# A change to a kernel

A Trainium2 kernel in Tile. Each change is traced through the code before it is run; then its result is given, and at the end why.

## The inputs

From the reference program:

~~~python
D_MODEL = 1024
BATCH = 1
SEQ = 512
DEPTH = 2
A_HEADS = 4
A_HEAD_DIM = 64
A_WIDTH = A_HEADS * 2 * A_HEAD_DIM
Q_BLOCK = 128
B_WIDTH = 512
B_GROUPS = 4
B_GROUP_DIM = B_WIDTH // B_GROUPS
B_CHUNK = 128
C_HEADS = 8
C_HEAD_DIM = 64
C_WIDTH = C_HEADS * C_HEAD_DIM
C_PATTERNS = ((128, 1), (512, 4), (2048, 16))
C_BLOCK = 128
N_BRANCH = 3
BRANCH_WIDTH = 512
IN_COLS = 4 * A_WIDTH + 3 * B_WIDTH + 4 * C_WIDTH + N_BRANCH * D_MODEL
ROPE_THETA = 500000.0
ROPE_FRAC = 4
EPS = 1e-6
kernel_name = 'hybrid_diffattn_sgu_dilated_gated_merge'
_drawn_inputs = setup_inputs
def setup_inputs(seed: int = 0) -> dict:
    key = jax.random.key(seed)
    ks = jax.random.split(key, 16)
    f32 = jnp.float32
    x = jax.random.normal(ks[0], (BATCH, SEQ, D_MODEL), f32)
    positions = jnp.broadcast_to(jnp.arange(SEQ, dtype=jnp.int32)[None, :], (BATCH, SEQ))
    norm_g = 1.0 + 0.05 * jax.random.normal(ks[1], (DEPTH, D_MODEL), f32)
    w_in = jax.random.normal(ks[2], (DEPTH, D_MODEL, IN_COLS), f32) * D_MODEL ** -0.5
    lam_q1 = 0.1 * jax.random.normal(ks[3], (DEPTH, A_HEAD_DIM), f32)
    lam_k1 = 0.1 * jax.random.normal(ks[4], (DEPTH, A_HEAD_DIM), f32)
    lam_q2 = 0.1 * jax.random.normal(ks[5], (DEPTH, A_HEAD_DIM), f32)
    lam_k2 = 0.1 * jax.random.normal(ks[6], (DEPTH, A_HEAD_DIM), f32)
    subln_g = 1.0 + 0.05 * jax.random.normal(ks[7], (DEPTH, 2 * A_HEAD_DIM), f32)
    sgu_ln_g = 1.0 + 0.05 * jax.random.normal(ks[8], (DEPTH, B_WIDTH), f32)
    sgu_ln_b = 0.02 * jax.random.normal(ks[9], (DEPTH, B_WIDTH), f32)
    sgu_w = jax.random.normal(ks[10], (DEPTH, B_GROUPS, B_CHUNK, B_CHUNK), f32) * B_CHUNK ** -0.5
    sgu_b = 1.0 + 0.1 * jax.random.normal(ks[11], (DEPTH, B_GROUPS, B_CHUNK), f32)
    w_branch = jax.random.normal(ks[12], (DEPTH, N_BRANCH, BRANCH_WIDTH, D_MODEL), f32) * BRANCH_WIDTH ** -0.5
    w_out = jax.random.normal(ks[13], (DEPTH, D_MODEL, D_MODEL), f32) * (2.0 * D_MODEL) ** -0.5
    final_g = 1.0 + 0.05 * jax.random.normal(ks[14], (D_MODEL,), f32)
    return {'x': x, 'positions': positions, 'norm_g': norm_g, 'w_in': w_in,
            'lam_q1': lam_q1, 'lam_k1': lam_k1, 'lam_q2': lam_q2, 'lam_k2': lam_k2,
            'subln_g': subln_g, 'sgu_ln_g': sgu_ln_g, 'sgu_ln_b': sgu_ln_b,
            'sgu_w': sgu_w, 'sgu_b': sgu_b, 'w_branch': w_branch, 'w_out': w_out,
            'final_g': final_g}
def setup_inputs(seed=0):
    import zlib
    import numpy as np
    out = dict(_drawn_inputs(seed))
    spreads = {}
    factors = {'lam_q1': 2.984,
     'lam_k1': 3.338,
     'lam_q2': 3.522,
     'subln_g': 4.694,
     'sgu_ln_g': 8.0,
     'sgu_ln_b': 28.677,
     'sgu_b': 2.706}
    for name, (base, spread) in spreads.items():
        noise = np.random.default_rng([zlib.crc32(name.encode()), seed]).standard_normal(out[name].shape)
        drawn = base * np.exp(spread * noise) if base else spread * noise
        out[name] = __import__('jax').numpy.asarray(drawn.astype(out[name].dtype))
    for name, factor in factors.items():
        out[name] = (out[name] * factor).astype(out[name].dtype)
    return out
~~~

## The kernel

This version passes the check below. Parts that the changes do not touch are left out, as marked.

~~~python
import math
from functools import partial
from contextlib import ExitStack, contextmanager
import concourse.bass as bass
import concourse.tile as tile
from concourse import mybir
from concourse._compat import with_exitstack
from concourse.masks import make_identity
F32 = mybir.dt.float32
F32R = mybir.dt.float32r
BF16 = mybir.dt.bfloat16
I32 = mybir.dt.int32
AF = mybir.ActivationFunctionType
ALU = mybir.AluOpType
AX = mybir.AxisListType
PSUM = bass.MemoryType.PSUM
P = 128
D = 1024
S = 512
DEPTH = 2
KC = D // P
EPS = 1e-6
BIG = 3.0e38
GELU_C = math.sqrt(2.0 / math.pi)
C_AQ, C_AK, C_AV, C_AZ = 0, 512, 1024, 1536
C_U, C_VB, C_BZ = 2048, 2560, 3072
C_CQ, C_CK, C_CV, C_CZ = 3584, 4096, 4608, 5120
C_GL = 5632
BR_A, BR_B, BR_C = 0, 1, 2
RAWB = 2
PRIO = 300
LOMOD = 5
FIRST_G = 32
FILLS = 25
STEPS = ((0, 1), (2,), (3,))
PAIRS = (("q", 0, "k", 0), ("z", 0, "q", 1), ("k", 1, "z", 1), ("q", 2, "k", 2), ("z", 2, "q", 3), ("k", 3, "z", 3))
NEEDS = ((0,), (1, 2), (3,), (4, 5))
NEEDS_Z = (1, 2, 4, 5)
EIGHT = {("pp", br, i) for br in (BR_A, BR_C) for i in range(6) if (br, i) != (BR_C, 5)}
EIGHT |= {("bz2", 0), ("bz2", 2), ("gl2", BR_B, 0)}
def plan():
    start = [("vb",), ("val", BR_A), ("val", BR_C), ("pp", BR_A, 0)]
    a = [("pp", BR_A, 1), ("pp", BR_A, 2), ("u2", 0)] + [("pp", BR_A, i) for i in range(3, 6)]
    a += [("u2", 2), ("vbg", 0), ("bz2", 0), ("vbg", 1), ("pp", BR_C, 0), ("vbg", 2)]
    c = [("pp", BR_C, 1), ("vbg", 3), ("pp", BR_C, 2), ("vbn",)] + [("pp", BR_C, i) for i in range(3, 6)] + [("bz2", 2)]
    gl = [("gl2", n, d) for d in (0, 2, 4, 6) for n in (BR_B, BR_A, BR_C)]
    pb = [("pb", n, d) for d in (0, 2, 4, 6) for n in (BR_B, BR_A, BR_C)]
    end = gl[:1] + [("after", "C"), ("sgu",)] + gl[1:2]
    for i in range(12):
        end += [pb[i], ("pb", pb[i][1], pb[i][2] + 1)] + gl[i + 2 : i + 3]
    return start + a + [("after", "A")] + c + end + [("out",)]
COLS = {BR_A: (C_AQ, C_AK, C_AV, C_AZ), BR_C: (C_CQ, C_CK, C_CV, C_CZ)}
def pair_units(it, a, b):
    return [("T", a), ("T", b)] if it in EIGHT else [("S", a, b)]
# ... lines 55 to 75 left out
GROUPS = [u for it in plan() for u in item_units(it)]
UNITS = [u for g in GROUPS for u in ([("T", g[1]), ("T", g[2])] if g[0] == "S" else [g])]
NU = len(UNITS)
NSLOT = 6
@with_exitstack
def hybrid_kernel(ctx: ExitStack, tc, xT, posr, wpack, tabs, cvec, pvec, rvec, lamv, sguw, outT):
    nc = tc.nc
    V, A, G, T = nc.vector, nc.scalar, nc.gpsimd, nc.tensor
    SE = (G, V, G, G)
    def pool(name, bufs=1, **kw):
        return ctx.enter_context(tc.tile_pool(name=name, bufs=bufs, **kw))
    const = pool("const")
    wp = pool("wp")
    per = pool("per")
    att = pool("att")
    tmp = pool("tmp")
    sm = pool("sm", bufs=4)
    dr = pool("dr", space=bass.MemoryType.DRAM)
    pj_p = pool("pj", bufs=2, space=PSUM)
    s_p = pool("s", bufs=1, space=PSUM)
    to_p = pool("to", bufs=4, space=PSUM)
    def t2k(tag, bufs=2, dt=F32, name=None):
        return tmp.tile([P, S], dt, tag=tag, bufs=bufs, name=name or tag)
    def t4k(tag, bufs, dt=F32, name=None):
        return att.tile([P, 2, S], dt, tag=tag, bufs=bufs, name=name or tag)
    def ps_pj():
        return pj_p.tile([P, S], F32, tag="pj", name="ps_pj")
    def ps_s():
        return s_p.tile([P, 2, S], F32, tag="s", name="ps_s")
    def ps_to():
        return to_p.tile([P, S], F32, tag="to", name="ps_to")
    raws, slots = {}, []
    newest = [None, None]
    @contextmanager
    def behind_weights():
        with tc.issue_after(newest[0]), tc.issue_after(newest[1]):
            yield
    made, used, loaded, split_up = [0], [0], [0], [0]
    def load():
        while loaded[0] < min(split_up[0] + RAWB, NU * DEPTH):
            raws[loaded[0]] = raw = wp.tile([P, 1024], F32, tag="raw", bufs=RAWB, name="raw")
            nc.sync.dma_start(out=raw, in_=wpack[loaded[0]])
            loaded[0] += 1
    def load_half(u, i):
        if i == 0:
            raws[u] = wp.tile([P, 1024], F32, tag="raw", bufs=RAWB, name="raw")
            loaded[0] += 1
        nc.sync.dma_start(out=raws[u][:, i * S : i * S + S], in_=wpack[u, :, i * S : i * S + S])
    def slot(src, dst=None):
        if dst is None:
            made[0] += 1
            hi = wp.tile([P, S], F32R, tag="whi", bufs=NSLOT, name="whi")
            lo = wp.tile([P, S], F32R, tag="wlo", bufs=NSLOT, name="wlo")
# ... lines 129 to 176 left out
    def ahead(n=NSLOT):
        while made[0] - used[0] < n:
            if next(wgen, 0) == 0:
                return
    def take(n):
        while len(slots) < n:
            next(wgen)
        out = slots[:n]
        del slots[:n]
        return out
    def spent(n):
        used[0] += n
        ahead()
    one = const.tile([P, 1], F32, name="one")
    V.memset(one, 1.0)
    A.activation(out=one, in_=one, func=AF.Copy)
    pv = const.tile([P, 42], F32, name="pv")
# ... lines 194 to 197 left out
    cv = const.tile([P, 12], F32, name="cv")
    posi = const.tile([P, 32], I32, name="posi")
    tab = const.tile([P, 2, S], F32, name="tab")
    xh = per.tile([P, KC, S], F32R, name="xh")
    xl = per.tile([P, KC, S], F32R, name="xl")
    mh = per.tile([P, 4, 4, 256], F32R, name="mh")
    ml = per.tile([P, 4, 4, 256], F32R, name="ml")
    class X:
        def __init__(self, first=False):
            self.first = first
            self.h = att.tile([P, KC, S], F32R, tag="vs", name="xuh")
            self.l = []
            self.f = []
            self.ss = t2k("ob", name="ssum")
            self.sq = {}
        def raw(self, kc):
            if kc % 2 == 0:
                self.f.append(t4k(("pth", "ptl")[kc // 4], 3, name="xf"))
            return self.f[kc // 2][:, kc % 2, :]
        def take(self, kc, l):
            xf = self.f[kc // 2][:, kc % 2, :]
            if kc % 2 == 0:
                self.l.append(t4k(("kh", "q")[kc // 4], 2, F32R, name="xul"))
            xl_ = self.l[kc // 2][:, kc % 2, :]
            A.activation(out=self.h[:, kc, :], in_=xf, func=AF.Copy, scale=ng[:, l, kc : kc + 1])
            V.scalar_tensor_tensor(
                out=xl_, in0=xf, scalar=ng[:, l, kc : kc + 1], in1=self.h[:, kc, :].bitcast(F32), op0=ALU.mult,
                op1=ALU.subtract,
            )
            self.square(kc)
        def square(self, kc, c=slice(0, S), part=False):
            xf = self.f[kc // 2][:, kc % 2, c]
            if kc == 0:
                A.activation(out=self.ss[:, c], in_=xf, func=AF.Square)
            else:
                sq = t2k("t1", name="sq")
                A.activation(out=sq[:, c], in_=xf, func=AF.Square)
                if part and kc >= KC - 2:
                    self.sq[kc] = sq
                    return
                (V if kc == KC - 1 or self.first or c.start else G).tensor_tensor(out=self.ss[:, c], in0=self.ss[:, c], in1=sq[:, c], op=ALU.add)
        def pair(self, kc):
            return self.h[:, kc, :], self.l[kc // 2][:, kc % 2, :]
    x0 = X(True)
# ... lines 242 to 245 left out
    ident = const.tile([P, P], F32, name="ident")
    make_identity(nc, ident)
    ones = const.tile([P, P], F32, name="ones")
    V.memset(ones, 1.0)
    mhalf = const.tile([P, 4], F32, name="mhalf")
    V.memset(mhalf, -0.5)
    cosr = const.tile([P, S], F32, name="cosr")
    sinr = const.tile([P, S], F32, name="sinr")
    neglam = const.tile([P, DEPTH], F32, name="neglam")
    sg = const.tile([P, DEPTH], F32, name="sg")
    def tables():
# ... lines 257 to 261 left out
        hl = sm.tile([P, 2, 32], F32R, tag="r32", bufs=1, name="r32r")
# ... lines 263 to 265 left out
        V.tensor_copy(out=ang, in_=posi)
        V.tensor_scalar(out=ang, in0=ang, scalar1=cv[:, 0:1], scalar2=None, op0=ALU.mult)
        V.tensor_copy(out=hl[:, 0, :], in_=ang)
        V.tensor_tensor(out=hl[:, 1, :], in0=ang, in1=hl[:, 0, :].bitcast(F32), op=ALU.subtract)
        def frac(t, k, mg):
            G.tensor_scalar(out=k, in0=t, scalar1=mg, scalar2=mg, op0=ALU.add, op1=ALU.subtract)
            G.tensor_tensor(out=t, in0=t, in1=k, op=ALU.subtract)
# ... lines 273 to 279 left out
        V.tensor_reduce(out=turns, in_=t.rearrange("p (i c) -> p c i", i=10), axis=AX.X, op=ALU.add)
        frac(turns, kk, M0)
        A.activation(out=sn, in_=turns, func=AF.Sin, scale=2.0 * math.pi)
        G.tensor_scalar(out=nsn, in0=sn, scalar1=-1.0, scalar2=None, op0=ALU.mult)
        V.scalar_tensor_tensor(out=m, in0=turns, scalar=-1.0, in1=turns, op0=ALU.mult, op1=ALU.max)
        A.activation(out=cs, in_=m, func=AF.Sin, scale=-2.0 * math.pi, bias=cv[:, 1:2])
        trig = dr.tile([3, 8, S], F32, name="trig")
# ... lines 287 to 292 left out
    def lambdas():
# ... lines 294 to 299 left out
        le = const.tile([P, DEPTH * 2], F32, name="le")
# ... lines 301 to 304 left out
        A.activation(out=le, in_=le, func=AF.Exp)
# ... lines 306 to 319 left out
    def rms_sum(sqs):
        n = sqs[0].shape[-1] // P
        ps2 = ps_s()
# ... lines 323 to 325 left out
        sums = [ps2[:, b % 2 if n == 2 else 0, b : b + 1] for b in range(n)]
# ... lines 327 to 330 left out
        ro = sm.tile([P, 4], F32, tag="ro", name="ro")[:, :n]
        for o, p in [(ro, ps2[:, 0, :n])] if n == 4 else [(ro[:, b : b + 1], sums[b]) for b in range(n)]:
            V.tensor_scalar(out=o, in0=p, scalar1=1.0 / D, scalar2=EPS, op0=ALU.mult, op1=ALU.add)
        rp = sm.tile([P, 4], F32, tag="rp", bufs=2, name="rp")[:, :n]
        G.tensor_tensor(out=rp, in0=ro, in1=mhalf[:, :n], op=ALU.pow)
        return rp
    def rms_spread(rp):
        n = rp.shape[-1]
        dg = t2k("ob", name="dg")[:, : n * P]
        V.tensor_tensor(
            out=dg.rearrange("p (b j) -> p b j", b=n), in0=ident.unsqueeze(1).to_broadcast([P, n, P]),
            in1=rp.unsqueeze(2).to_broadcast([P, n, P]), op=ALU.mult,
        )
        bc = ps_s()[:, 1, : n * P]
        T.matmul(bc, lhsT=ones, rhs=dg, start=True, stop=True)
        return bc
    def mm3(ps, wh, wl, mh, ml, first, last):
        T.matmul(ps, lhsT=wh, rhs=mh, start=first, stop=False)
        T.matmul(ps, lhsT=wh, rhs=ml, start=False, stop=False)
        T.matmul(ps, lhsT=wl, rhs=mh, start=False, stop=last)
    def split(dst_h, dst_l, src, e=V):
        A.activation(out=dst_h, in_=src, func=AF.Copy)
        e.tensor_tensor(out=dst_l, in0=src, in1=dst_h.bitcast(F32), op=ALU.subtract)
    def proj_T(ps, src):
        for i, (wh, wl) in enumerate(take(2)):
            wh, wl = (w.rearrange("p (k c) -> p k c", k=4) for w in (wh, wl))
            for k in range(4):
                kc = 4 * i + k
                mm3(ps, wh[:, k, :], wl[:, k, :], *src(kc), kc == 0, kc == KC - 1)
                if k == 3:
                    spent(1)
                yield 0.65
    def proj_M(banks, src, at):
        for k2 in range(4):
            for i, (wh, wl) in enumerate(take(2)):
                kc = 2 * k2 + i
                mh_, ml_ = src(kc)
                for tb in range(4):
                    ts = slice(tb * P, (tb + 1) * P)
                    T.matmul(banks[tb], lhsT=mh_[:, ts], rhs=wh, start=kc == 0, stop=False)
                    T.matmul(banks[tb], lhsT=ml_[:, ts], rhs=wh, start=False, stop=False)
                    T.matmul(banks[tb], lhsT=mh_[:, ts], rhs=wl, start=False, stop=kc == KC - 1)
                    if tb == 3:
                        spent(1)
                    yield 0.65
                if kc in at:
                    at[kc]()
    def xs(kc):
        return xh[:, kc, :], xl[:, kc, :]
    swap = list(range(8, 16)) + list(range(0, 8)) + list(range(16, 32))
    def rope(z, out):
        sh = t2k("ob", name="rsh")
        V.stream_shuffle(out=sh, in_=z, mask=swap)
        V.tensor_tensor(out=out, in0=z, in1=cosr, op=ALU.mult)
        G.tensor_tensor(out=sh, in0=sh, in1=sinr, op=ALU.mult)
        G.tensor_tensor(out=out, in0=out, in1=sh, op=ALU.add)
        return out
    def silu2(ps, z=None):
        if z is None:
            z = t2k("z", 5)
        th = t2k("z", 5, name="th")
        A.activation(out=th, in_=ps, func=AF.Tanh, scale=0.5)
        V.scalar_tensor_tensor(out=z, in0=th, scalar=1.0, in1=ps, op0=ALU.add, op1=ALU.mult)
        return z
    def gelu2(z, out):
        n = z.shape[-1]
        w = t2k("t1", name="gw")[:, :n]
        th = t2k("z", 5, name="gth")[:, :n]
        A.activation(out=w, in_=z, func=AF.Square)
        V.scalar_tensor_tensor(out=w, in0=w, scalar=1.0 / 0.044715, in1=z, op0=ALU.add, op1=ALU.mult)
        A.activation(out=th, in_=w, func=AF.Tanh, scale=0.044715 * GELU_C)
        V.scalar_tensor_tensor(out=out, in0=th, scalar=1.0, in1=z, op0=ALU.add, op1=ALU.mult)
    HALF = (slice(0, 64), slice(64, 128))
    LT, RT = slice(0, 256), slice(256, 512)
    def mixes(xf):
        todo = []
        def rest():
            for h, i, m in todo:
                split(mh[:, i, 2 * h : 2 * h + 2, :], ml[:, i, 2 * h : 2 * h + 2, :], m)
            todo.clear()
# ... lines 411 to 423 left out
        yield
    def seven(bank=ps_to):
        def prod(src):
            ((wh, wl),) = take(1)
            wh, wl = (w.rearrange("p (k c) -> p k c", k=4) for w in (wh, wl))
            ps = bank()[:, :256]
            for k in range(4):
                mm3(ps, wh[:, k, :], wl[:, k, :], *src(k), k == 0, k == 3)
                if k == 3:
                    spent(1)
                yield 0.325
            return ps
        def quarter(i, c):
            return lambda k: (xh[:, 4 * i + k, c], xl[:, 4 * i + k, c])
        def mixed(i):
            return lambda k: (mh[:, i, k, :], ml[:, i, k, :])
# ... lines 440 to 442 left out
        def add(out, ps, o, e=V):
            e.tensor_tensor(out=out, in0=ps, in1=o, op=ALU.add)
        p = yield from prod(quarter(0, LT))
        A.activation(out=e1, in_=p, func=AF.Copy)
# ... lines 447 to 449 left out
        A.activation(out=z2[:, LT], in_=p, func=AF.Copy)
# ... lines 451 to 461 left out
    def layer(l, xu, parts):
        last = l == DEPTH - 1
        done = set()
        qk = {}
# ... lines 466 to 470 left out
        def new_y(name="yf"):
            return att.tile([P, 4, S], F32, tag="yf", bufs=3, name=name)
        def i_vb():
            sgu["vb"] = vb = new_y("vb")
            sgu["uz"] = [t4k(t, 3, name="uz") for t in ("pth", "ptl")]
            st = sm.tile([P, 4, 6], F32, tag="st", bufs=1, name="st")
            def norm_sum():
                norm["rst"] = rms_sum([xu.ss])
            def spread():
                bc = rms_spread(norm["rst"])
                norm["rbc"] = rbc = t2k("sh", name="rbc")
                A.activation(out=rbc, in_=bc, func=AF.Copy)
            banks = [ps_to() for _ in range(4)]
            yield from proj_M(banks, xu.pair, {1: norm_sum, 4: spread})
            mv = sm.tile([P, 4, 2], F32, tag="mv", bufs=1, name="mv")
            rv = sm.tile([P, 4, 1], F32, tag="rv", bufs=1, name="rv")
            sgu["norm"] = st, mv, rv
            for tb in range(4):
                A.activation(out=vb[:, tb, :], in_=banks[tb], func=AF.Copy, scale=norm["rst"][:, tb : tb + 1])
        def prepare(kc):
            with behind_weights():
                xsc = xu.f[kc // 2][:, kc % 2, :]
                V.scalar_tensor_tensor(
                    out=xsc, in0=xsc, scalar=ng[:, l, kc : kc + 1], in1=norm["rbc"], op0=ALU.mult, op1=ALU.mult
                )
                if kc:
                    split_x(kc - 1)
        def split_x(kc):
            split(xh[:, kc, :], xl[:, kc, :], xu.f[kc // 2][:, kc % 2, :])
        def mix(kc):
            with behind_weights():
                if kc == 0:
                    split_x(KC - 1)
                    norm["mix"] = mixes(xu.f)
                next(norm["mix"])
                if kc == KC - 1:
                    next(norm["mix"])
                    if l == 0:
                        lambdas()
                if kc == 2:
                    gating()
        def pair(it, use, bank=ps_pj):
            if it not in EIGHT:
                z = yield from seven(bank)
            for i in range(2):
                if it in EIGHT:
                    ps = ps_pj()
                    yield from proj_T(ps, xs)
                    use(i, ps, False)
                else:
                    use(i, z[i], True)
        def i_after(name):
            while name not in done:
                yield 1e6
        def i_u2(g):
            yield from pair(("u2", g), lambda i, z, own: gelu2(z, sgu["uz"][g // 2][:, i, :]))
        def i_vbg(tb):
            st, mv, rv = sgu["norm"]
            o = sgu["vb"][:, tb, :]
            gelu2(o, o)
            V.bn_stats(out=st[:, tb, :], in_=o)
            V.bn_aggr(out=mv[:, tb, :], in_=st[:, tb : tb + 1, :])
            return
            yield
        def i_vbn():
# ... lines 536 to 539 left out
            nb = sm.tile([P, 4], F32, tag="nb", bufs=1, name="nb")
# ... lines 541 to 547 left out
        def i_bz2(g):
            def use(i, z, own):
                uz = sgu["uz"][g // 2][:, i, :]
                G.tensor_tensor(out=uz, in0=uz, in1=silu2(z, z if own else None), op=ALU.mult)
            yield from pair(("bz2", g), use)
        def i_sgu():
            vb, uz = sgu["vb"], sgu["uz"]
            t = att.tile([P, 2, 4, S], F32R, tag="vs", name="yB")
# ... lines 556 to 577 left out
        def gating():
            sgu["w"] = add, wc = [att.tile([P, S], F32, tag="kl", bufs=2, name="sgw") for _ in range(2)]
            with behind_weights():
                nc.scalar.dma_start(out=add, in_=rvec[l : l + 1, :].partition_broadcast(P))
                nc.scalar.dma_start(out=wc, in_=sguw[l])
            w4 = wc.rearrange("p (g t) -> p g t", g=4)
            G.affine_select(
                out=w4, in_=w4, pattern=[[0, 4], [1, P]], base=0, channel_multiplier=-1, compare_op=ALU.is_ge,
                fill=0.0,
            )
        def gating_add():
            add, wc = sgu["w"]
            pw = ps_s()[:, 0, :]
            T.matmul(pw, lhsT=ones, rhs=wc, start=True, stop=True)
            for g in range(4):
                gs = slice(g * P, (g + 1) * P)
                V.scalar_tensor_tensor(
                    out=add[:, gs], in0=pw[:, gs], scalar=ln[:, l, 1, g : g + 1], in1=add[:, gs], op0=ALU.mult,
                    op1=ALU.add,
                )
        def i_val(br):
            if br == BR_A:
                val[br] = v = new_y("va")
                ps2 = ps_s()
                banks = [ps_pj(), ps_pj(), ps2[:, 0, :], ps2[:, 1, :]]
                yield from proj_M(banks, xu.pair, {kc: partial(prepare, kc) for kc in range(KC)})
                for tb in range(4):
                    A.activation(
                        out=v[:, tb, :], in_=banks[tb], func=AF.Copy, scale=norm["rst"][:, tb : tb + 1]
                    )
                return
            banks = [ps_to() for _ in range(4)]
            yield from proj_M(banks, xu.pair, {kc: partial(mix, kc) for kc in range(KC)})
            val[br] = v = att.tile([P, 4, 8, P], F32R, tag="vs", name="vs")
            for tb in range(4):
                p8 = banks[tb].rearrange("p (h e) -> p h e", h=8)
                r, o = norm["rst"][:, tb : tb + 1], v[:, tb]
                A.activation(out=o[:, :, 0:64], in_=p8, func=AF.Copy, scale=r)
                V.scalar_tensor_tensor(
                    out=o[:, :, 64:128], in0=p8, scalar=r, in1=o[:, :, 0:64].bitcast(F32), op0=ALU.mult,
                    op1=ALU.subtract,
                )
            gating_add()
        def i_pp(br, i):
            def use(n, ps, own):
                kind, h = PAIRS[i][2 * n : 2 * n + 2]
                if kind == "z":
                    qk[br, h, "z"] = silu2(ps, ps if own else None)
                    return
                t1 = rope(ps, ps if own else t2k("z", 5, name="t1"))
                hl = qk[br, h, kind] = t4k("q" if kind == "q" else "kh", 2, F32R, name=kind)
                split(hl[:, 0, :], hl[:, 1, :], t1)
            yield from pair(("pp", br, i), use, ps_to if (br, i) == (BR_A, 0) else ps_pj)
        gth, acc = {}, {}
        def i_gl2(n, d):
            def use(i, z, own):
                th = z if own else t2k("z", 5, name="gth")
                A.activation(out=th, in_=z, func=AF.Tanh, scale=0.5)
                gth[n, d + i] = th
            yield from pair(("gl2", n, d), use, ps_pj if (n, d) in ((BR_B, 0), (BR_A, 0)) else ps_to)
        def take_y(n):
            tags = ("kh", "q") if n == BR_A else ("pth", "ptl")
            hl = [[t4k(t, 2 if n == BR_A else 3, F32R, name="y") for _ in range(2)] for t in tags]
            yhl[n] = hl
            for h in range(4):
                split(hl[0][h // 2][:, h % 2, :], hl[1][h // 2][:, h % 2, :], ny[n][:, h, :])
        wbs = {}
        def i_pb(n, d):
            if d == 0 and n != BR_B:
                take_y(n)
            if d % 2 == 0:
# ... lines 649 to 665 left out
            if n == BR_C:
                if d % 2 == 0:
                    if d < 6:
                        t = att.tile([P, 2, 2, S], F32R, tag="yf", bufs=3, name="mg")
# ... lines 670 to 674 left out
        def merged(kc):
            return mg[kc // 2][0][:, kc % 2, :], mg[kc // 2][1][:, kc % 2, :]
# ... lines 677 to 709 left out
        def final(c):
            x_ = xn[0]
            bc = rms_spread(rms_sum([x_.ss[:, c], x_.sq[KC - 2][:, c], x_.sq[KC - 1][:, c]]))
            for e in range(KC):
                xf = x_.f[e // 2][:, e % 2, c]
                V.scalar_tensor_tensor(out=xf, in0=xf, scalar=fg[:, e : e + 1], in1=bc, op0=ALU.mult, op1=ALU.mult)
                (nc.sync, nc.scalar)[e % 2].dma_start(out=outT[e, :, c], in_=xf)
        fns = {
            "vb": i_vb, "vbg": i_vbg, "vbn": i_vbn, "after": i_after, "u2": i_u2, "bz2": i_bz2, "sgu": i_sgu, "val": i_val, "pp": i_pp, "gl2": i_gl2, "pb": i_pb, "out": i_out,
        }
        def dense(items):
            for it in items:
                yield from fns[it[0]](*it[1:])
                done.add(it)
        late, ons = [], []
        def scores(br, h, step, r0=None):
            q, k = qk[br, h, "q"], qk[br, h, "k"]
            pss = ps_s()
            at, w0 = {}, 0
            for i in step:
                at[i] = slice(w0, w0 + (i + 1) * P)
                w0 = at[i].stop
            for i in step:
                qs = slice(i * P, (i + 1) * P)
                W = (i + 1) * P
                for t, (a, b) in enumerate(((0, 1), (1, 0), (0, 0))):
                    for m in range(2):
                        with tc.high_priority(offset=PRIO):
                            T.matmul(
                                pss[:, m, at[i]], lhsT=q[HALF[m], a, qs], rhs=k[HALF[m], b, :W], start=t == 0,
                                stop=t == 2,
                            )
            pr = t4k("pr", 2)
            rds = {}
            for i in step:
                W = (i + 1) * P
                nm = sm.tile([P, 2], F32, tag="nm", name="nm")
                den = sm.tile([P, 2], F32, tag="den", name="den")
                for m in range(2):
                    o = pr[:, m, at[i]]
                    V.tensor_tensor_reduce(
                        out=o, in0=pss[:, m, at[i]], in1=tab[:, 0 if br == BR_A else 1, S - W :], op0=ALU.add,
                        op1=ALU.min, scale=-0.125, scalar=BIG, accum_out=nm[:, m : m + 1],
                    )
                    A.activation(
                        out=o, in_=o, func=AF.Exp, scale=-1.0, bias=nm[:, m : m + 1], accum_out=den[:, m : m + 1],
                    )
                rds[i] = rd = sm.tile([P, 2], F32, tag="rd", name="rd") if r0 is None else r0[:, i, :]
                V.reciprocal(out=rd, in_=den)
                if br == BR_A:
                    c = sm.tile([P, 1], F32, tag="c", name="c")
                    V.tensor_scalar(
                        out=c, in0=den[:, 0:1], scalar1=rd[:, 1:2], scalar2=neglam[:, l : l + 1], op0=ALU.mult,
                        op1=ALU.mult,
                    )
                    V.scalar_tensor_tensor(
                        out=pr[:, 0, at[i]], in0=pr[:, 1, at[i]], scalar=c, in1=pr[:, 0, at[i]], op0=ALU.mult,
                        op1=ALU.add,
                    )
                else:
                    for m in range(2):
                        o = pr[:, m, at[i]]
                        A.activation(out=o, in_=o, func=AF.Copy, scale=rd[:, m : m + 1])
            return {i: (pr[:, :, at[i]], rds[i]) for i in step}
        def transposed(pr, m, i):
            pt = ps_to().rearrange("p (j q) -> p j q", j=4)
            for j in range(i + 1):
                T.transpose(pt[:, j, :], pr[:, m, j * P : (j + 1) * P], ident)
            return pt[:, : i + 1, :]
        def attention_a(fill):
            v = val[BR_A]
            yf = new_y()
            ny[BR_A] = yf
            prev = None
            for n in range(13):
                cur = None
                if n < 12:
                    h, step = n // 3, STEPS[n % 3]
                    need(*(("pp", BR_A, i_) for i_ in NEEDS[h]))
                    if n % 3 == 0:
                        po = ps_to().rearrange("p (i e) -> p i e", i=4)
                        r0 = sm.tile([P, 4, 2], F32, tag="r0", bufs=2, name="r0")
                        so = sm.tile([P, 4], F32, tag="so", bufs=2, name="so")
                    cur = (h, scores(BR_A, h, step, r0), po, r0, so)
                    fill()
                if prev is not None:
                    h, prs, po_, r0_, so_ = prev
                    pTs = {}
                    for i, (pr, rd) in prs.items():
                        pt = transposed(pr, 0, i)
                        pTs[i] = pT = att.tile([P, 4, P], F32, tag="pth", bufs=3, name="pT")
                        A.activation(out=pT[:, : i + 1, :], in_=pt, func=AF.Copy)
                    if late and 0 not in prs:
                        late.pop(0)()
                    fill()
                    for i, pT in pTs.items():
                        for j in range(i + 1):
                            T.matmul(
                                po_[:, i, :], lhsT=pT[:, j, :], rhs=v[:, j, h * P : (h + 1) * P], start=j == 0,
                                stop=j == i,
                            )
                        junk = tmp.tile([P, P], BF16, tag="junk", bufs=1, name="junk")
                        A.activation(
                            out=junk, in_=po_[:, i, :], func=AF.Square, scale=r0_[:, i, 0:1],
                            accum_out=so_[:, i : i + 1],
                        )
                    if 3 in prs:
                        G.tensor_scalar(out=so_, in0=so_, scalar1=1.0 / P, scalar2=EPS, op0=ALU.mult, op1=ALU.add)
                        G.tensor_tensor(out=so_, in0=so_, in1=mhalf, op=ALU.pow)
                        G.tensor_tensor(out=so_, in0=so_, in1=r0_[:, :, 0], op=ALU.mult)
                        def scaled(po_=po_, r0_=so_):
                            on = t2k("ob", name="on").rearrange("p (i e) -> p i e", i=4)
                            for i in range(4):
                                A.activation(out=on[:, i, :], in_=po_[:, i, :], func=AF.Copy, scale=r0_[:, i : i + 1])
                            return on
                        def finish(h=h):
                            on = ons.pop()
                            need(("pp", BR_A, NEEDS_Z[h]))
                            pt = ps_to()
                            for b in range(4):
                                T.transpose(pt[:, b * P : (b + 1) * P], on[:, b, :], ident)
                            V.scalar_tensor_tensor(
                                out=yf[:, h, :], in0=pt, scalar=sg[:, l : l + 1], in1=qk[BR_A, h, "z"], op0=ALU.mult,
                                op1=ALU.mult,
                            )
                        late.extend((lambda: ons.append(scaled()), finish))
                prev = cur
            fill()
        def attention_c(fill):
            yf = new_y()
            ny[BR_C] = yf
            prev = None
            for n in range(13):
                cur = None
                if n < 12:
                    h, step = n // 3, STEPS[n % 3]
                    need(*(("pp", BR_C, i_) for i_ in NEEDS[h]))
                    if n % 3 == 0:
                        po = [ps_to() for _ in range(2)]
                    if n % 3 < 2:
                        pts = []
                        for m in range(2):
                            ph = att.tile([P, 4, 256], F32R, tag="pth", bufs=3, name="pth")
                            pl = att.tile([P, 4, 256], F32R, tag="ptl", bufs=3, name="ptl")
                            for t in (ph, pl):
                                G.memset(t[:, step[0] + 1, 0:P].bitcast(F32), 0.0)
                            pts.append((ph, pl))
                    cur = (h, scores(BR_C, h, step), po, pts)
                    fill()
                if late:
                    late.pop(0)()
                if prev is not None:
                    h, prs, po_, pts_ = prev
                    for m in range(2):
                        for i, (pr, _) in prs.items():
                            pt = transposed(pr, m, i)
                            o = slice((i % 2) * P, (i % 2 + 1) * P)
                            split(pts_[m][0][:, : i + 1, o], pts_[m][1][:, : i + 1, o], pt)
                        fill(0.5)
                    i = max(prs)
                    if i % 2:
                        need(("val", BR_C))
                        v = val[BR_C]
                        c = slice((i - 1) * P, (i + 1) * P)
                        for m in range(2):
                            for j in range(i + 1):
                                for s_, pt in enumerate(pts_[m]):
                                    T.matmul(
                                        po_[m][:, c], lhsT=v[:, j, 2 * h + m, :], rhs=pt[:, j, :],
                                        start=j + s_ == 0, stop=j == i and s_ == 1,
                                    )
                    if i == 3:
                        need(("pp", BR_C, NEEDS_Z[h]))
                        ob = t2k("ob")
                        for m in range(2):
                            A.activation(out=ob[HALF[m]], in_=po_[m][64:128], func=AF.Copy)
                            V.tensor_tensor(out=ob[HALF[m]], in0=po_[m][0:64], in1=ob[HALF[m]], op=ALU.add)
                        V.scalar_tensor_tensor(
                            out=yf[:, h, :], in0=ob, scalar=0.5, in1=qk[BR_C, h, "z"], op0=ALU.mult, op1=ALU.mult
                        )
                prev = cur
        stream = dense(parts)
        debt = [0.0]
        def pull():
            return next(stream, None)
        def need(*its):
            for it in its:
                while it not in done:
                    debt[0] -= pull()
        def run(fn, budget, name):
            debt[0] = 0.0
            def fill(w=1.0):
                debt[0] += budget / FILLS * w
                while debt[0] > 0:
                    debt[0] -= pull()
            fn(fill)
            done.add(name)
        def cost(first, after):
            flat = {"vbn": 0.0, "vbg": 0.0}
            items = parts[parts.index(first) + 1 : parts.index(after)]
            return sum(flat.get(it[0], 10.4 if it in EIGHT else 9.1) for it in items)
# ... lines 911 to 916 left out
    x1d = dr.tile([KC, P, S], F32, name="x1d")
# ... lines 918 to 940 left out
def _pack(i):
# ... lines 942 to 972 left out
    return {
        "in_xT": c(i["x"].reshape(S, D).T).reshape(KC, P, S),
        "in_posr": c(np.tile(i["positions"].reshape(16, 32), (8, 1))),
# ... lines 976 to 983 left out
def kernel(**inputs):
# ... lines 985 to 990 left out
    args = [
        nc.dram_tensor(name, a.shape, mybir.dt.from_np(a.dtype), kind="ExternalInput").ap()
        for name, a in arrays.items()
    ]
    args.append(nc.dram_tensor("out_0", (KC, P, S), F32, kind="ExternalOutput").ap())
# ... lines 996 to 1001 left out
~~~

## The check

Each version is built for the chip and then run in the instruction-level simulator with its race detector on. The run must end, and the outputs must be finite and agree with the reference within bounds. A version can fail by a data race, a semaphore race, a deadlock, NaN or inf, wrong values, a read of memory that it has not written, or a refusal by the build. The simulator fills memory that was never written with NaN and refuses most reads of bytes that still belong to an earlier tile. Tile gives a tile its slot at its first write; tiles of one tag take their slots in the order in which the code first writes them, while other ready work may be reordered; a deadlock over slots is found when the kernel is built.

## Change 1, to the kernel above

~~~diff
--- before.py
+++ after.py
@@ -31,8 +31,9 @@
 PRIO = 300
 LOMOD = 5
 FIRST_G = 32
-FILLS = 25
-STEPS = ((0, 1), (2,), (3,))
+FILLS = 17
+STEPS = ((0, 1, 2), (3,))
+NS = len(STEPS)
 PAIRS = (("q", 0, "k", 0), ("z", 0, "q", 1), ("k", 1, "z", 1), ("q", 2, "k", 2), ("z", 2, "q", 3), ("k", 3, "z", 3))
 NEEDS = ((0,), (1, 2), (3,), (4, 5))
 NEEDS_Z = (1, 2, 4, 5)
@@ -93,7 +94,7 @@
     dr = pool("dr", space=bass.MemoryType.DRAM)
     pj_p = pool("pj", bufs=2, space=PSUM)
     s_p = pool("s", bufs=1, space=PSUM)
-    to_p = pool("to", bufs=4, space=PSUM)
+    to_p = pool("to", bufs=3, space=PSUM)
     def t2k(tag, bufs=2, dt=F32, name=None):
         return tmp.tile([P, S], dt, tag=tag, bufs=bufs, name=name or tag)
     def t4k(tag, bufs, dt=F32, name=None):
@@ -101,9 +102,13 @@
     def ps_pj():
         return pj_p.tile([P, S], F32, tag="pj", name="ps_pj")
     def ps_s():
-        return s_p.tile([P, 2, S], F32, tag="s", name="ps_s")
+        return s_p.tile([P, 3, S], F32, tag="s", name="ps_s")
     def ps_to():
         return to_p.tile([P, S], F32, tag="to", name="ps_to")
+    turn = [0]
+    def ps_gl():
+        turn[0] += 1
+        return ps_to() if turn[0] % 4 else ps_s()[:, 0, :]
     raws, slots = {}, []
     newest = [None, None]
     @contextmanager
@@ -480,7 +485,7 @@
                 bc = rms_spread(norm["rst"])
                 norm["rbc"] = rbc = t2k("sh", name="rbc")
                 A.activation(out=rbc, in_=bc, func=AF.Copy)
-            banks = [ps_to() for _ in range(4)]
+            banks = [ps_to() for _ in range(3)] + [ps_pj()]
             yield from proj_M(banks, xu.pair, {1: norm_sum, 4: spread})
             mv = sm.tile([P, 4, 2], F32, tag="mv", bufs=1, name="mv")
             rv = sm.tile([P, 4, 1], F32, tag="rv", bufs=1, name="rv")
@@ -598,15 +603,15 @@
         def i_val(br):
             if br == BR_A:
                 val[br] = v = new_y("va")
-                ps2 = ps_s()
-                banks = [ps_pj(), ps_pj(), ps2[:, 0, :], ps2[:, 1, :]]
+                ps3 = ps_s()
+                banks = [ps3[:, b, :] for b in range(3)] + [ps_pj()]
                 yield from proj_M(banks, xu.pair, {kc: partial(prepare, kc) for kc in range(KC)})
                 for tb in range(4):
                     A.activation(
                         out=v[:, tb, :], in_=banks[tb], func=AF.Copy, scale=norm["rst"][:, tb : tb + 1]
                     )
                 return
-            banks = [ps_to() for _ in range(4)]
+            banks = [ps_to() for _ in range(3)] + [ps_pj()]
             yield from proj_M(banks, xu.pair, {kc: partial(mix, kc) for kc in range(KC)})
             val[br] = v = att.tile([P, 4, 8, P], F32R, tag="vs", name="vs")
             for tb in range(4):
@@ -634,7 +639,7 @@
                 th = z if own else t2k("z", 5, name="gth")
                 A.activation(out=th, in_=z, func=AF.Tanh, scale=0.5)
                 gth[n, d + i] = th
-            yield from pair(("gl2", n, d), use, ps_pj if (n, d) in ((BR_B, 0), (BR_A, 0)) else ps_to)
+            yield from pair(("gl2", n, d), use, ps_pj if (n, d) in ((BR_B, 0), (BR_A, 0)) else ps_gl)
         def take_y(n):
             tags = ("kh", "q") if n == BR_A else ("pth", "ptl")
             hl = [[t4k(t, 2 if n == BR_A else 3, F32R, name="y") for _ in range(2)] for t in tags]
@@ -725,30 +730,33 @@
         def scores(br, h, step, r0=None):
             q, k = qk[br, h, "q"], qk[br, h, "k"]
             pss = ps_s()
-            at, w0 = {}, 0
+            pr = t4k("pr", 2)
+            if step == (3,):
+                at = {(m, 3): pss[:, 2 * m, :] for m in range(2)}
+                to = {3: pr}
+            else:
+                pr1 = t2k("sh", name="pr1").rearrange("p (m k) -> p m k", m=2)
+                at = {(m, 0): pss[:, 2 * m, 0:P] for m in range(2)}
+                at |= {(0, 1): pss[:, 1, :256], (1, 1): ps_to()[:, :256]}
+                at |= {(m, 2): pss[:, 2 * m, P:S] for m in range(2)}
+                to = {0: pr[:, :, 0:P], 1: pr1, 2: pr[:, :, P:S]}
             for i in step:
-                at[i] = slice(w0, w0 + (i + 1) * P)
-                w0 = at[i].stop
-            for i in step:
-                qs = slice(i * P, (i + 1) * P)
-                W = (i + 1) * P
                 for t, (a, b) in enumerate(((0, 1), (1, 0), (0, 0))):
                     for m in range(2):
                         with tc.high_priority(offset=PRIO):
                             T.matmul(
-                                pss[:, m, at[i]], lhsT=q[HALF[m], a, qs], rhs=k[HALF[m], b, :W], start=t == 0,
-                                stop=t == 2,
+                                at[m, i], lhsT=q[HALF[m], a, i * P : (i + 1) * P], rhs=k[HALF[m], b, : (i + 1) * P],
+                                start=t == 0, stop=t == 2,
                             )
-            pr = t4k("pr", 2)
             rds = {}
             for i in step:
                 W = (i + 1) * P
                 nm = sm.tile([P, 2], F32, tag="nm", name="nm")
                 den = sm.tile([P, 2], F32, tag="den", name="den")
                 for m in range(2):
-                    o = pr[:, m, at[i]]
+                    o = to[i][:, m, :]
                     V.tensor_tensor_reduce(
-                        out=o, in0=pss[:, m, at[i]], in1=tab[:, 0 if br == BR_A else 1, S - W :], op0=ALU.add,
+                        out=o, in0=at[m, i], in1=tab[:, 0 if br == BR_A else 1, S - W :], op0=ALU.add,
                         op1=ALU.min, scale=-0.125, scalar=BIG, accum_out=nm[:, m : m + 1],
                     )
                     A.activation(
@@ -763,14 +771,14 @@
                         op1=ALU.mult,
                     )
                     V.scalar_tensor_tensor(
-                        out=pr[:, 0, at[i]], in0=pr[:, 1, at[i]], scalar=c, in1=pr[:, 0, at[i]], op0=ALU.mult,
+                        out=to[i][:, 0, :], in0=to[i][:, 1, :], scalar=c, in1=to[i][:, 0, :], op0=ALU.mult,
                         op1=ALU.add,
                     )
                 else:
                     for m in range(2):
-                        o = pr[:, m, at[i]]
+                        o = to[i][:, m, :]
                         A.activation(out=o, in_=o, func=AF.Copy, scale=rd[:, m : m + 1])
-            return {i: (pr[:, :, at[i]], rds[i]) for i in step}
+            return {i: (to[i], rds[i]) for i in step}
         def transposed(pr, m, i):
             pt = ps_to().rearrange("p (j q) -> p j q", j=4)
             for j in range(i + 1):
@@ -781,13 +789,13 @@
             yf = new_y()
             ny[BR_A] = yf
             prev = None
-            for n in range(13):
+            for n in range(4 * NS + 1):
                 cur = None
-                if n < 12:
-                    h, step = n // 3, STEPS[n % 3]
+                if n < 4 * NS:
+                    h, step = n // NS, STEPS[n % NS]
                     need(*(("pp", BR_A, i_) for i_ in NEEDS[h]))
-                    if n % 3 == 0:
-                        po = ps_to().rearrange("p (i e) -> p i e", i=4)
+                    if n % NS == 0:
+                        po = []
                         r0 = sm.tile([P, 4, 2], F32, tag="r0", bufs=2, name="r0")
                         so = sm.tile([P, 4], F32, tag="so", bufs=2, name="so")
                     cur = (h, scores(BR_A, h, step, r0), po, r0, so)
@@ -797,11 +805,14 @@
                     pTs = {}
                     for i, (pr, rd) in prs.items():
                         pt = transposed(pr, 0, i)
-                        pTs[i] = pT = att.tile([P, 4, P], F32, tag="pth", bufs=3, name="pT")
+                        pTs[i] = pT = att.tile([P, 4, P], F32, tag=("ptl", "pth", "pth", "ptl")[i], bufs=3, name="pT")
                         A.activation(out=pT[:, : i + 1, :], in_=pt, func=AF.Copy)
-                    if late and 0 not in prs:
+                    if late:
                         late.pop(0)()
                     fill()
+                    if 0 in prs:
+                        po_.append(ps_to().rearrange("p (i e) -> p i e", i=4))
+                    po_ = po_[0]
                     for i, pT in pTs.items():
                         for j in range(i + 1):
                             T.matmul(
@@ -832,61 +843,62 @@
                                 out=yf[:, h, :], in0=pt, scalar=sg[:, l : l + 1], in1=qk[BR_A, h, "z"], op0=ALU.mult,
                                 op1=ALU.mult,
                             )
-                        late.extend((lambda: ons.append(scaled()), finish))
+                        ons.append(scaled())
+                        late.append(finish)
                 prev = cur
             fill()
         def attention_c(fill):
             yf = new_y()
             ny[BR_C] = yf
             prev = None
-            for n in range(13):
+            for n in range(4 * NS + 1):
                 cur = None
-                if n < 12:
-                    h, step = n // 3, STEPS[n % 3]
+                if n < 4 * NS:
+                    h, step = n // NS, STEPS[n % NS]
                     need(*(("pp", BR_C, i_) for i_ in NEEDS[h]))
-                    if n % 3 == 0:
-                        po = [ps_to() for _ in range(2)]
-                    if n % 3 < 2:
-                        pts = []
-                        for m in range(2):
-                            ph = att.tile([P, 4, 256], F32R, tag="pth", bufs=3, name="pth")
-                            pl = att.tile([P, 4, 256], F32R, tag="ptl", bufs=3, name="ptl")
-                            for t in (ph, pl):
-                                G.memset(t[:, step[0] + 1, 0:P].bitcast(F32), 0.0)
-                            pts.append((ph, pl))
-                    cur = (h, scores(BR_C, h, step), po, pts)
+                    cur = (h, scores(BR_C, h, step))
                     fill()
                 if late:
                     late.pop(0)()
                 if prev is not None:
-                    h, prs, po_, pts_ = prev
-                    for m in range(2):
-                        for i, (pr, _) in prs.items():
+                    h, prs = prev
+                    for i, (pr, _) in prs.items():
+                        if i % 2 == 0:
+                            pts = []
+                            for m in range(2):
+                                ph = att.tile([P, 4, 256], F32R, tag="pth", bufs=3, name="pth")
+                                pl = att.tile([P, 4, 256], F32R, tag="ptl", bufs=3, name="ptl")
+                                for t in (ph, pl):
+                                    G.memset(t[:, i + 1, 0:P].bitcast(F32), 0.0)
+                                pts.append((ph, pl))
+                        for m in range(2):
                             pt = transposed(pr, m, i)
                             o = slice((i % 2) * P, (i % 2 + 1) * P)
-                            split(pts_[m][0][:, : i + 1, o], pts_[m][1][:, : i + 1, o], pt)
+                            split(pts[m][0][:, : i + 1, o], pts[m][1][:, : i + 1, o], pt)
                         fill(0.5)
-                    i = max(prs)
-                    if i % 2:
+                        if i % 2 == 0:
+                            continue
                         need(("val", BR_C))
                         v = val[BR_C]
-                        c = slice((i - 1) * P, (i + 1) * P)
+                        po = ps_to().rearrange("p (m c) -> p m c", m=2)
                         for m in range(2):
                             for j in range(i + 1):
-                                for s_, pt in enumerate(pts_[m]):
+                                for s_, pt in enumerate(pts[m]):
                                     T.matmul(
-                                        po_[m][:, c], lhsT=v[:, j, 2 * h + m, :], rhs=pt[:, j, :],
+                                        po[:, m, :], lhsT=v[:, j, 2 * h + m, :], rhs=pt[:, j, :],
                                         start=j + s_ == 0, stop=j == i and s_ == 1,
                                     )
-                    if i == 3:
-                        need(("pp", BR_C, NEEDS_Z[h]))
-                        ob = t2k("ob")
+                        c = slice((i - 1) * P, (i + 1) * P)
+                        if i == 1:
+                            ob = t2k("ob")
                         for m in range(2):
-                            A.activation(out=ob[HALF[m]], in_=po_[m][64:128], func=AF.Copy)
-                            V.tensor_tensor(out=ob[HALF[m]], in0=po_[m][0:64], in1=ob[HALF[m]], op=ALU.add)
-                        V.scalar_tensor_tensor(
-                            out=yf[:, h, :], in0=ob, scalar=0.5, in1=qk[BR_C, h, "z"], op0=ALU.mult, op1=ALU.mult
-                        )
+                            A.activation(out=ob[HALF[m], c], in_=po[64:128, m, :], func=AF.Copy)
+                            V.tensor_tensor(out=ob[HALF[m], c], in0=po[0:64, m, :], in1=ob[HALF[m], c], op=ALU.add)
+                        if i == 3:
+                            need(("pp", BR_C, NEEDS_Z[h]))
+                            V.scalar_tensor_tensor(
+                                out=yf[:, h, :], in0=ob, scalar=0.5, in1=qk[BR_C, h, "z"], op0=ALU.mult, op1=ALU.mult
+                            )
                 prev = cur
         stream = dense(parts)
         debt = [0.0]
~~~

### Trace

1. The hunks, in order.
- `FILLS` 25→17; `STEPS` becomes `((0,1,2),(3,))`, `NS`=2.
- Pool `to`: 4→3 slots. Tag `s`: `[P,3,S]`, one slot. New `ps_gl`: three `to` tiles, then one `s` tile.
- `i_vb`: banks are 3×`to` + 1×`pj`.
- `i_val` A: 3 banks of `s` + `pj`. `i_val` C: 3×`to` + `pj`.
- `i_gl2`: `ps_gl` replaces `ps_to`.
- `scores`: new map `at[m,i]` over `pss` plus one `to` tile; new `pr1` on tag `sh`.
- `attention_a`: 9 trips; `po` made late; `pT` on `ptl`/`pth`; `scaled()` runs at once.
- `attention_c`: `pts` made in the consumer; one `po` per odd `i`; `ob` (tag `ob`) made at `i == 1`.

2. PSUM space. `pj` 2×1 + `s` 1×3 + `to` 3×1 = 8 banks, as before (2+2+4). It fits.

3. Start of a layer. `i_vb` holds three `to` slots and one `pj` slot until the four copies into `vb`. `norm_sum` and `spread` take the `s` slot in turn, and their readers do not depend on the banks. `rms_sum` indexes `ps2[:, 0 or 1, ...]`, in range for 3 banks. `i_val` A takes `s` after `rbc` is copied and uses the second `pj` slot. `i_val` C waits for the `to` banks, freed by `i_vb`'s copies. `lambdas` and `mixes` are left out. No cycle appears here.

4. Score banks. Step (0,1,2): m=0 writes bank 0 columns 0:128 (i=0), bank 1 0:256 (i=1), bank 0 128:512 (i=2; rhs width 384 matches). m=1 writes bank 2 (i=0, i=2) and a separate `to` tile (i=1). The Trainium skill, PSUM — Partial Sum Buffer, warns that two row tiles must not write one bank together. `HALF[0]` and `HALF[1]` are different row tiles: could they share a bank? m=0 uses banks 0 and 1, m=1 uses bank 2 and the `to` tile, so they never do. Does the `start` of i=2 spoil i=0 in bank 0? All three i=0 matmuls precede it, and the same page states that matmuls complete in program order and that a start clears bits, not data. The i=0 values survive. Step (3,) uses banks 0 and 2.

5. Shapes in the softmax. `to[0]` is 128 wide, `pr1` 256, `to[2]` 384, `to[3]` 512, each equal to W. `nm`, `den`, `rd`, `c` have 4 slots and a step makes at most 3. `pr1` shares `sh` (2 slots) with `rbc`, released after the last `prepare`; one `pr1` per head is read one trip later.

6. `to` slots in `attention_a`. n=0: at11(h0), freed by the reduce. n=1: pt0, pt1, pt2, each freed by its copy, then po(h0). n=2: po held; at11(h1), pt3; `scaled()` frees po. n=3: pt0–pt2, `finish`'s pt, po(h1). At most one long-lived tile plus short ones. `po_ = po_[0]` rebinds only the local; `cur` carries the list, filled at n=1 before n=2 reads it. `scaled()` runs on the current defaults, and `finish` pops at n=3. The last `finish` goes to `attention_c` n=0.

7. `pT` tags in A. `uz` tiles: `pth` and `ptl`, one each, first written by u2(0) and u2(2), held until `i_sgu`. That leaves 2 slots per tag. A trip makes `ptl`(0), `pth`(1), `pth`(2), or `ptl`(3): two on `pth` plus `uz` is 3. Each `pT` is freed by matmuls written before the next allocation, so this fits exactly.

8. `pts` in C. n=1, i=0 allocates two `pth` and two `ptl`; with `uz` both tags are full. The i=1 matmuls free them, and the i=2 memsets come after those in code. The zeroed block `t[:, i+1, 0:P]` with the splits covers j=0..i+1, all 256 columns. `po[:, m, :]` groups run m=0 then m=1 in one bank, sequentially, as in step 4.

9. Tag `ob`, 2 slots, in A. `on` is held from n=2 to n=3's `finish`, across one fill. `rope` takes `rsh` from `ob`, but each `rsh` is written and freed inside one call, so the other slot cycles. `need(NEEDS_Z)` inside `finish` likewise adds one `rsh` at a time. In C n=0, `on`(h3) is freed by the popped `finish`.

10. Tag `ob` in C. `ob` is first written at n=1, i=1, columns 0:256, completed at n=2, i=3, and freed by the final `scalar_tensor_tensor`. It now spans `need`, fills and ropes. Only one `ob` lives at once; `rsh` cycles in the second slot. A `pull` never suspends inside `rope`. The `e1` tile of `seven` has its tag in left-out lines. Could fill pull ("sgu") or `ps_gl` work during C? `i_after("C")` yields 1e6 until C ends; only gl2(B,0) precedes it, on `ps_pj`.

11. Tag `z`, 5 slots. Gates are held from `silu2` until their head finishes. With two trips per head, `need` drives the order: n=2 needs pp 1, 2 (z0, z1), freed at n=3 and n=5 in A. Fill budget per call rises (17 fills: A has 8+8+1 = 17; C has 8 plus 16×0.5 = 16), so the stream runs at about the same pace relative to the heads. Can `q`/`kh` (2 slots) be overrun? A has about 115 units, 6.8 per fill. Three fills precede scores at n=2; pp1 and pp2 (20.8) are done there, and u2(0) buffers before pp3 makes q2, by which time h0's scores are written. pp4 makes q3 at about cumulative 50; scores(h1, step 3) at n=3 follows 5 fills, 34 units. In C, pp3 (q2) starts after about 21 units; h0's last scores at n=1 follow one fill. q3 arrives near 42; n=3 follows about 5.5 fill weights of roughly 4, about 22. The producers stay behind the last readers.

12. `ps_gl`. `prod` takes `bank()[:, :256]`; the fourth call gives bank 0 of `s`, a legal matmul target. How many products `seven` keeps alive together is left out; three `to` and one `s` rotate through four banks as before. `rms_sum` in `final`, another `ps_s()` user, comes later. `i_sgu`, `i_pb` and `i_out` are left out and may use `to`, now 3 slots.

13. Engine operands. `A.activation` reads `po[64:128, m, :]`, and `V.tensor_tensor` takes one PSUM input and one SBUF input, legal. Both touch one PSUM tile, which Tile orders by bank. GpSimd touches only SBUF.

14. Weighing. No printed line yields a certain fault. The possible ones are a slot deadlock on `to`, `ob` or `pth` through left-out code. The riskiest new access is the i=2 score write into bank 0 beside i=0; the `for i in step` outer loop closes it by finishing i=0 first. The version is expected to pass.

Verdict before the run: it passes the check (chance of passing: 66 in 100).

### Result

The version passed the check. It also gave the right result on a Trainium2 chip.

## Why change 1 passed

A near version failed with a data race:

~~~text
PsumBankConflict: PSUM bank conflict (core 0): PE WRITE(ps_s_874) and the earlier PE WRITE(ps_s_874) both use PSUM bank 3, partitions 0-31, and nothing orders them: the earlier instruction is PE instruction #374 and engine PE is only synchronized with PE instructions through #353. PSUM collision: two Tensor Engine matmuls from different row tiles (stationary operands at SBUF partitions 0 and 64, tiling mode 64x128) write the same PSUM bank quadrant (partitions 0-127 and 0-127) without ordering. The PE array runs different row tiles of one tiling mode concurrently; on trn2 this is NRT error 1004 (PSUM_COLLISION) at 4 or more fp32 columns per matmul and silently wrong sums at 1-2 columns.
[cut]
~~~

From that version to this one:

~~~diff
--- before.py
+++ after.py
@@ -735,15 +735,13 @@
                 at = {(m, 3): pss[:, 2 * m, :] for m in range(2)}
                 to = {3: pr}
-                runs = (((0, 3), (1, 3)),)
             else:
                 pr1 = t2k("sh", name="pr1").rearrange("p (m k) -> p m k", m=2)
                 at = {(m, 0): pss[:, 2 * m, 0:P] for m in range(2)}
-                at |= {(m, 1): pss[:, 1, 256 * m : 256 * m + 256] for m in range(2)}
+                at |= {(0, 1): pss[:, 1, :256], (1, 1): ps_to()[:, :256]}
                 at |= {(m, 2): pss[:, 2 * m, P:S] for m in range(2)}
                 to = {0: pr[:, :, 0:P], 1: pr1, 2: pr[:, :, P:S]}
-                runs = ((0, 1), (1, 0)), ((0, 2), (1, 2)), ((0, 0), (1, 1))
-            for run_ in runs:
+            for i in step:
                 for t, (a, b) in enumerate(((0, 1), (1, 0), (0, 0))):
-                    for m, i in run_:
+                    for m in range(2):
                         with tc.high_priority(offset=PRIO):
                             T.matmul(
@@ -798,5 +796,5 @@
                     need(*(("pp", BR_A, i_) for i_ in NEEDS[h]))
                     if n % NS == 0:
-                        po = ps_to().rearrange("p (i e) -> p i e", i=4)
+                        po = []
                         r0 = sm.tile([P, 4, 2], F32, tag="r0", bufs=2, name="r0")
                         so = sm.tile([P, 4], F32, tag="so", bufs=2, name="so")
@@ -813,4 +811,7 @@
                         late.pop(0)()
                     fill()
+                    if 0 in prs:
+                        po_.append(ps_to().rearrange("p (i e) -> p i e", i=4))
+                    po_ = po_[0]
                     for i, pT in pTs.items():
                         for j in range(i + 1):
@@ -843,5 +844,6 @@
                                 op1=ALU.mult,
                             )
-                        late.extend((lambda: ons.append(scaled()), finish))
+                        ons.append(scaled())
+                        late.append(finish)
                 prev = cur
             fill()
~~~

The riskiest place is the packing of three score blocks into PSUM in `scores`. The rule comes from the Trainium skill, PSUM — Partial Sum Buffer: two TensorE writes from different row tiles must not reach one bank together. `HALF[0]` and `HALF[1]` start at partitions 0 and 64, so they are different row tiles.

The line that keeps this right is `at |= {(0, 1): pss[:, 1, :256], (1, 1): ps_to()[:, :256]}`. With it, m=0 writes banks 0 and 1 of `pss`, and m=1 writes bank 2 and a separate `to` tile. The kernel before the change was protected by `pss[:, m, at[i]]`, one bank per m.

The near version had `pss[:, 1, 256 * m : 256 * m + 256]`, putting both halves in bank 1 on disjoint columns. It separated them only by issue order through `runs`. The message reports two unordered PE writes to `ps_s_874` in PSUM bank 3, with stationary operands at partitions 0 and 64. Bank 1 is the only bank of `pss` that both halves write there, so within `scores` the pair is (0,1) and (1,1). The message gives error 1004 on trn2, in agreement with the skill page.

The new tile takes one of three `to` slots, and `po = []` postpones only the making of `po` to the next trip; its first write was there already.

The trace in hindsight. The forecast was right. Step 4 decided it, by showing that the halves share no bank. Step 14 named a lesser risk, i=2 beside i=0, rather than the row-tile split.

Step 11 miscounts. "about 115 units": `cost` over the items between `("pp", BR_A, 0)` and `("after", "A")` (its call is left out) gives 7×10.4 + 2×9.1 = 91, about 5.4 per fill, not 6.8. "34 units": the five fills before scores at n=3 then give about 27, still short of q3 at about 50. "about 5.5 fill weights": in C it is 5 (1 + 1 + 1.5 + 1 + 0.5).

Steps 3, 10 and 12 rested on left-out lines. The pass settles the slot-deadlock doubts on `to`, `ob` and `pth`.

To carry over. When score matmuls whose stationary operands start at different partitions (0 and 64) are repacked into PSUM, list the bank each row tile writes. No bank quadrant may take both in one tiling mode without ordering; disjoint columns and issue order do not separate them.
